# A change to a kernel

A Trainium2 kernel in Tile. Each change is traced through the code before it is run; then its result is given, and at the end why.

## The inputs

From the reference program:

~~~python
D_MODEL = 1024
BATCH = 1
SEQ = 128
DEPTH = 2
DEC_BATCH = 1
DEC_SEQ = 512
PAST_LEN = 128
N_GROUPS = 4
GROUP_W = D_MODEL // N_GROUPS
HEAD_DIM = 64
CONV_CH = GROUP_W
CONV_WIDTH = 3
SGU_W = GROUP_W
SGU_HEADS = SGU_W // HEAD_DIM
CHUNK = 128
MLA_HEADS = 4
MLA_NOPE = 64
MLA_ROPE = 32
MLA_V = GROUP_W // MLA_HEADS
MLA_Q_LORA = D_MODEL // 4
MLA_KV_LORA = D_MODEL // 8
SWA_HEADS = GROUP_W // HEAD_DIM
SWA_KV_HEADS = 2
SWA_GROUP = SWA_HEADS // SWA_KV_HEADS
SWA_WINDOW = 128
SWA_BLOCK = 128
Q_BLOCK = 128
MLP_HIDDEN = 4 * D_MODEL
GRID_W = 64
ROPE_THETA = 10000.0
EPS = 1e-6
N_MOD = 6
IN_COLS = 3 * CONV_CH + 2 * SGU_W + MLA_Q_LORA + MLA_KV_LORA + MLA_ROPE + (SWA_HEADS + 2 * SWA_KV_HEADS) * HEAD_DIM
MLA_SCALE = (MLA_NOPE + MLA_ROPE) ** -0.5
SWA_SCALE = HEAD_DIM ** -0.5
NEG_INF = -1e30
kernel_name = 'hybrid_flow_prefix_step'
~~~

The reference program's inputs, by name, type and shape:

~~~text
x_prompt: float32 [1, 128, 1024]
x_sample: float32 [1, 512, 1024]
cache_mla_ckv: float32 [1, 2, 128, 128]
cache_mla_kpe: float32 [1, 2, 128, 32]
cache_swa_k: float32 [1, 2, 128, 2, 64]
cache_swa_v: float32 [1, 2, 128, 2, 64]
c: float32 [1, 1024]
c_ctx: float32 [1024]
w_ada: float32 [2, 1024, 6144]
b_ada: float32 [2, 6144]
norm1: float32 [2, 1024]
norm2: float32 [2, 1024]
w_in: float32 [2, 1024, 2208]
conv_w: float32 [2, 3, 256]
sgu_norm: float32 [2, 256]
sgu_w: float32 [2, 4, 128, 128]
sgu_b: float32 [2, 4, 128]
mla_q_norm: float32 [2, 256]
mla_w_q_up: float32 [2, 256, 384]
mla_kv_norm: float32 [2, 128]
mla_w_kv_up: float32 [2, 128, 512]
swa_sink: float32 [2, 4]
w_out: float32 [2, 1024, 1024]
mlp_w1: float32 [2, 1024, 4096]
mlp_w2: float32 [2, 4096, 1024]
final_norm: float32 [1024]
~~~

## The kernel

This version passes the check below. Parts that the changes do not touch are left out, as marked.

~~~python
from contextlib import ExitStack
import numpy as np
import concourse.bass as bass
import concourse.tile as tile
from concourse import mybir
from concourse._compat import with_exitstack
from concourse.masks import make_identity
F32 = mybir.dt.float32
F32R = mybir.dt.float32r
BF16 = mybir.dt.bfloat16
AF = mybir.ActivationFunctionType
ALU = mybir.AluOpType
AX = mybir.AxisListType
PSUM = bass.MemoryType.PSUM
D = 1024
KT = 8
LAT = 512
CTX = 128
TOK = LAT + CTX
DEPTH = 2
HID = 4096
EPS = 1e-6
MLA_SCALE = 96 ** -0.5
SWA_SCALE = 0.125
GELU_C = 0.044715
K_FIRST = (0, 1, 2, 3, 6, 7, 4, 5)
K_PAIRS = (0, 4, 1, 5, 2, 6, 3, 7)
NB = 4
C1 = ((1, 1),)
C2 = ((1, 1, 0), (1, 0, 0), (1, 1, 0), (1, 0, 0), (1, 0, 0), (1, 0, 0), (1, 0, 0), (1, 0, 0), (0, 1, 0))
GELU_S = float(np.sqrt(2.0 / np.pi))
HALVES = ((0, 384), (384, 256))
HT = TOK // 2
REGIONS = (((0, 384, 0),), ((384, 128, 0), (512, 128, 1)))
U_SQ, U_SK, U_AC, U_AX, U_AB = 0, 2, 3, 5, 7
U_W1 = 9
U_W2 = 41
N_UNITS = 73
V_BADA, V_N1, V_N2, V_QN, V_CW, V_SB, V_END = 0, 48, 56, 64, 66, 72, 76
R_KV, R_SG, R_SINK, R_END = 0, 128, 384, 388
@with_exitstack
def step_kernel(ctx, tc, xT, wf, wt, wt3, wo1, wo2, wq, wkvs, wada, wnat, wnat2, vec, rows, fnorm, cvec, cache, kpec,
                masks, rope_s, rope_q, rope_k, o_y, o_ckv, o_kpe, o_k, o_v):
    nc = tc.nc
    const = ctx.enter_context(tc.tile_pool(name="const", bufs=1))
    pool_a = ctx.enter_context(tc.tile_pool(name="pa", bufs=12))
    pool_b = ctx.enter_context(tc.tile_pool(name="pb", bufs=6))
    pool_p = ctx.enter_context(tc.tile_pool(name="pp", bufs=5))
    rawp = ctx.enter_context(tc.tile_pool(name="raw", bufs=3))
    hlp = ctx.enter_context(tc.tile_pool(name="hl", bufs=4))
    t2 = ctx.enter_context(tc.tile_pool(name="t2", bufs=3))
    sm = ctx.enter_context(tc.tile_pool(name="sm", bufs=2))
    mm = ctx.enter_context(tc.tile_pool(name="mm", bufs=2, space=PSUM))
    fl = ctx.enter_context(tc.tile_pool(name="fl", bufs=2, space=PSUM))
    s2 = ctx.enter_context(tc.tile_pool(name="s2", bufs=2, space=PSUM))
    phase = {}
    def open_phase(name, **pools):
        phase["stack"] = ExitStack()
        for key, bufs in pools.items():
            phase[key] = phase["stack"].enter_context(
                tc.tile_pool(name=f"{key}_{name}", bufs=bufs, reuse_waits="tile"))
    def close_phase():
        phase.pop("stack").close()
    uid = [0]
    def nm(s):
        uid[0] += 1
        return f"{s}_{uid[0]}"
    turn = [0]
    def bank(s="bk", which=None):
        if which is None:
            which = turn[0]
            turn[0] ^= 1
        return (mm, fl)[which].tile([128, 512], F32, tag=("mm", "fl")[which], name=nm(s))
    def bank2(s="bk2"):
        return s2.tile([128, 2, 512], F32, tag="s2", name=nm(s))
    def ta(shape, s, dt=F32R):
        return pool_a.tile(shape, dt, tag="a", name=nm(s))
    def tb(shape, s, dt=F32R):
        return pool_b.tile(shape, dt, tag="b", name=nm(s))
    def tp(shape, s):
        return pool_p.tile(shape, F32, tag="p", name=nm(s))
    def tt(shape, s, dt=F32R):
        return phase["pt"].tile(shape, dt, tag="t", name=nm(s))
    def pair():
        return [ta([128, 2, TOK], "y") for _ in range(2)]
    def tmp2(shape, s):
        return t2.tile(shape, F32, tag="t2", name=nm(s))
    def f(ap):
        return ap.bitcast(F32)
    x = const.tile([128, KT, TOK], F32, name="x")
    cb = const.tile([128, 2, D], F32, name="cb")
    cs = const.tile([128, 2, KT], F32, name="cs")
    nc.sync.dma_start(out=cs, in_=cvec)
    vecs = []
    for l in range(DEPTH):
        vecs.append(const.tile([128, V_END], F32, name=f"vec{l}"))
# ... lines 97 to 99 left out
    ident = const.tile([128, 128], F32, name="ident")
    make_identity(nc, ident)
    ones = const.tile([128, 1], F32, name="ones")
    nc.vector.memset(ones, 1.0)
    mhalf = const.tile([128, 8], F32, name="mhalf")
    nc.gpsimd.memset(mhalf, -0.5)
    fn = const.tile([128, KT], F32, name="fn")
    def late_consts():
        nc.sync.dma_start(out=vecs[1], in_=vec[1])
        nc.sync.dma_start(out=fn, in_=fnorm)
    ce = const.tile([128, 2, KT], F32, name="ce")
# ... lines 111 to 114 left out
    def broadcast_c():
        for g in range(2):
            for j in range(2):
                ps = bank("cb")
                for i in range(4):
                    k = 4 * j + i
                    nc.tensor.matmul(ps[:, 128 * i:128 * (i + 1)], lhsT=cs[:, g, k:k + 1].to_broadcast([128, 128]),
                                     rhs=ident, start=True, stop=True)
                nc.scalar.copy(cb[:, g, 512 * j:512 * (j + 1)], ps)
    modt = [const.tile([128, 2, 48], F32, name=f"mod{l}") for l in range(DEPTH)]
    mods = [[modt[l][:, g, :] for g in range(2)] for l in range(DEPTH)]
    gains = [[[const.tile([128, KT], F32, name=f"gain{l}{g}{n}") for n in range(2)] for g in range(2)]
             for l in range(DEPTH)]
    def ada_tile(l, ct, pool=None):
        raw = pool([128, D], "adaw", F32) if pool else rawp.tile([128, D], F32, tag="raw", name=nm("adaw"))
        nc.sync.dma_start(out=raw, in_=wada[l, ct])
        junk = bank2("junk").rearrange("p a b -> p (a b)")
        for g in range(2):
            nc.vector.tensor_tensor_reduce(
                out=raw if g else junk, in0=raw, in1=cb[:, g, :], op0=ALU.mult, op1=ALU.add, scale=1.0,
                scalar=vecs[l][:, V_BADA + ct:V_BADA + ct + 1], accum_out=mods[l][g][:, ct:ct + 1])
        v, k = divmod(ct, KT)
        if v in (1, 4):
            gain(l, v // 4, k, 1)
    def gain(l, n, k, w):
        base, c0 = (V_N1, V_N2)[n], (KT, 4 * KT)[n] + k
        for g in range(2):
            nc.vector.scalar_tensor_tensor(
                out=gains[l][g][n][:, k:k + w], in0=mods[l][g][:, c0:c0 + w], scalar=1.0,
                in1=vecs[l][:, base + k:base + k + w], op0=ALU.add, op1=ALU.mult)
    class AdaRows:
        def __init__(self, k0, nk):
            self.k0, self.nk = k0, nk
            self.ps = bank2("adar") if nk == 4 else bank("adar").rearrange("p (v n) -> p v n", v=2)
        def step(self, k, raw):
            w = 128 * self.nk
            for v in range(2):
                nc.tensor.matmul(self.ps[0:2, v, :], lhsT=cs[:, :, k], rhs=raw[:, w * v:w * v + w],
                                 start=(k == 0 and (v == 0 or self.nk == 4)),
                                 stop=(k == KT - 1 and (v == 1 or self.nk == 4)))
# ... lines 155 to 170 left out
    def ada_stream():
        for v in range(2, 6):
            for k in range(KT):
                yield 0, v * KT + k
        for ct in range(48):
            yield 1, ct
    ada_it = ada_stream()
    def ada_steps(n, pool=None):
        for _ in range(n):
            t = next(ada_it, None)
            if t is not None:
                ada_tile(*t, pool)
    def load_unit(src, n=1024):
        raw = rawp.tile([128, 1024], F32, tag="raw", name=nm("raw"))
        nc.sync.dma_start(out=raw[:, :n], in_=src)
        hl = hlp.tile([128, 2, 1024], F32R, tag="hl", name=nm("hl"))
        nc.scalar.copy(hl[:, 0, :n], raw[:, :n])
        nc.vector.tensor_sub(hl[:, 1, :n], raw[:, :n], f(hl[:, 0, :n]))
        return hl
    def transpose(out, src):
        nc.tensor.transpose(out, src, ident)
    def mm3(out, lhs, rhs, start, stop, more=False):
        nc.tensor.matmul(out, lhsT=lhs[0], rhs=rhs[0], start=start, stop=False, skip_group_check=more)
        nc.tensor.matmul(out, lhsT=lhs[0], rhs=rhs[1], start=False, stop=False, skip_group_check=more)
        nc.tensor.matmul(out, lhsT=lhs[1], rhs=rhs[0], start=False, stop=stop, skip_group_check=more)
    def split(h_out, l_out, src):
        nc.scalar.copy(h_out, src)
        nc.vector.tensor_sub(l_out, src, f(h_out))
    class Norm:
        def __init__(self):
            self.rb = None
            self.s = tp([128, TOK], "ss")
        def add(self, k, t0, n):
            if k == 0:
                nc.scalar.activation(self.s[:, t0:t0 + n], x[:, k, t0:t0 + n], AF.Square)
                return
            sq = tmp2([128, 384], "sq")
            nc.scalar.activation(sq[:, :n], x[:, k, t0:t0 + n], AF.Square)
            nc.vector.tensor_add(self.s[:, t0:t0 + n], self.s[:, t0:t0 + n], sq[:, :n])
        def start(self):
            for k in range(KT):
                for t0, n in HALVES:
                    self.add(k, t0, n)
            self.rb = tp([128, TOK], "rbs")
            for half in range(2):
                rb = self.rstd(half)
                t0, n = HALVES[half]
                nc.scalar.copy(self.rb[:, t0:t0 + n], rb[:, :n])
        def rstd(self, half):
            t0, n = HALVES[half]
            nt = n // 128
            two = bank2("rb")
            rb, ps = two[:, 0, :], two[:, 1, :]
            for i in range(nt):
                nc.tensor.matmul(ps[:, i:i + 1], lhsT=self.s[:, t0 + 128 * i:t0 + 128 * (i + 1)],
                                 rhs=ones, start=True, stop=True)
            st = sm.tile([128, 2, 4], F32, tag="nst", name=nm("nst"))
# ... lines 228 to 235 left out
    def first_modulate():
        h = [ta([128, 2, TOK], "h") for _ in range(KT)]
        ar = AdaRows(0, 4)
        norm = Norm()
        broadcast_c()
        norm.start()
        for k in range(KT):
            raw = (tb if k % 2 == 0 or k >= 6 else tt)([128, D], "adan", F32)
            nc.sync.dma_start(out=raw, in_=wnat[k])
            ar.step(k, raw)
        ts = [None] * KT
        for i in range(3):
            two = ta([128, 2, TOK], "xr", F32)
            ts[2 * i], ts[2 * i + 1] = two[:, 0, :], two[:, 1, :]
        ts[6], ts[7] = tp([128, TOK], "xr"), tp([128, TOK], "xr")
        for k in range(KT):
            nc.vector.tensor_mul(ts[k], x[:, k, :], norm.rb)
        ar.finish()
        for k in (6, 7):
            ada_tile(0, k, tb)
            ada_tile(0, KT + k, tb)
        ar = AdaRows(4, 2)
        for k in range(0, KT, 2):
            raw = tb([128, 2, 512], "adan", F32)
            nc.sync.dma_start(out=raw, in_=wnat2[:, k:k + 2, :])
            for i in range(2):
                ar.step(k + i, raw[:, i, :])
        ar.finish()
        for k in K_FIRST:
            t = ts[k]
            for t0, n, g in ((0, LAT, 0), (LAT, CTX, 1)):
                nc.scalar.activation(t[:, t0:t0 + n], t[:, t0:t0 + n], AF.Identity,
                                     scale=gains[0][g][0][:, k:k + 1], bias=mods[0][g][:, k:k + 1])
            nc.scalar.copy(h[k][:, 0, :], t)
            nc.vector.tensor_sub(h[k][:, 1, :], t, f(h[k][:, 0, :]))
        late_consts()
        return h
    class Modulate:
        def __init__(self, norm, l, which):
            self.norm, self.l, self.which, self.sh = norm, l, which, (0, 24)[which]
            self.h, self.rb = [None] * KT, [None] * 2
            self.hf = None
        def step(self, half, k):
            if half == 0:
                self.h[k] = ta([128, 2, TOK], "h")
            if k == 0:
                self.rb[half] = self.norm.rstd(half)
            b0 = HALVES[half][0]
            t = tmp2([128, 384], "mt")
            for t0, n, g in REGIONS[half]:
                o = t0 - b0
                nc.vector.scalar_tensor_tensor(
                    out=t[:, o:o + n], in0=x[:, k, t0:t0 + n], scalar=gains[self.l][g][self.which][:, k:k + 1],
                    in1=self.rb[half][:, o:o + n], op0=ALU.mult, op1=ALU.mult)
            for t0, n, g in REGIONS[half]:
                o = t0 - b0
                shift = mods[self.l][g][:, self.sh + k:self.sh + k + 1]
                hh = self.h[k][:, 0, t0:t0 + n]
                nc.scalar.activation(hh, t[:, o:o + n], AF.Identity, bias=shift)
                if self.hf is not None:
                    nc.scalar.activation(self.hf[k % 4][:, k // 4, t0:t0 + n], t[:, o:o + n], AF.Identity,
                                         bias=shift)
                nc.vector.scalar_tensor_tensor(
                    out=self.h[k][:, 1, t0:t0 + n], in0=t[:, o:o + n], scalar=shift,
                    in1=f(hh), op0=ALU.add, op1=ALU.subtract)
    class Final:
        def __init__(self, norm):
            self.norm, self.rb, self.h = norm, [None] * 2, None
        def step(self, half, k):
            t0, n = HALVES[half]
            if k == 0:
                self.rb[half] = self.norm.rstd(half)
            if k % 2 == 0:
                self.y = ta([128, 2, 384], "yo", F32)
            nc.vector.scalar_tensor_tensor(out=self.y[:, k % 2, :n], in0=x[:, k, t0:t0 + n], scalar=fn[:, k:k + 1],
                                           in1=self.rb[half][:, :n], op0=ALU.mult, op1=ALU.mult)
            if k % 2:
                (nc.sync if k % 4 == 1 else nc.scalar).dma_start(out=o_y[:, k - 1:k + 1, t0:t0 + n],
                                                                 in_=self.y[:, :, :n])
    class Blocks(Modulate):
        def keep(self):
            self.hf = [cb.rearrange("p a b -> p (a b)")[:, :2 * TOK].rearrange("p (a b) -> p a b", a=2)]
            self.hf += [tb([128, 2, TOK], "hf", F32) for _ in range(3)]
        def sums(self, s):
            if s == 0:
                self.op = {k: [None] * 4 for k in ("b11", "b21", "b22", "t1", "t2", "t3", "t4")}
            op = self.op
            if s % 2 == 0:
                t3 = phase["me"].tile([128, 2, 2, HT], F32R, tag="t3", bufs=1, name=nm("t3")) if s else \
                    tb([128, 2, 2, HT], "t3")
                for k, two in (("t2", ta([128, 2, 2, HT], "t2")), ("t3", t3), ("t1", ta([128, 2, 2, HT], "t1"))):
                    op[k][s], op[k][s + 1] = two[:, 0], two[:, 1]
            h1, h2 = self.h[s], self.h[4 + s]
            op["b11"][s], op["b21"][s], op["b22"][s] = h1[:, :, :HT], h2[:, :, :HT], h2[:, :, HT:]
            op["t4"][s] = h1[:, :, HT:]
            fx = self.hf[s]
            b11, b12, b21, b22 = fx[:, 0, :HT], fx[:, 0, HT:], fx[:, 1, :HT], fx[:, 1, HT:]
            t3, t2_ = tmp2([128, HT], "t3"), tmp2([128, HT], "t2")
            nc.vector.tensor_sub(t3, b12, b22)
            nc.vector.tensor_sub(b12, b11, b12)
            nc.vector.tensor_add(t2_, b22, b12)
            nc.vector.tensor_sub(b21, b21, t2_)
            for k, src in (("t2", t2_), ("t3", t3), ("t1", b12), ("t4", b21)):
                split(op[k][s][:, 0, :], op[k][s][:, 1, :], src)
    def act(h, k, t0, n):
        return h[k][:, 0, t0:t0 + n], h[k][:, 1, t0:t0 + n]
    def gate_add(ps, m, half, l, gate, norm):
        b0 = HALVES[half][0]
        for t0, n, g in REGIONS[half]:
            nc.vector.scalar_tensor_tensor(
                out=x[:, m, t0:t0 + n], in0=ps[:, t0 - b0:t0 - b0 + n],
                scalar=mods[l][g][:, gate + m:gate + m + 1], in1=x[:, m, t0:t0 + n],
                op0=ALU.mult, op1=ALU.add)
        if norm is not None:
            norm.add(m, *HALVES[half])
    def layer(l, h, next_norm, nxt):
        vl = vecs[l]
        lay = phase["lay"]
        wide = tt([128, 768], "wide", F32)
        nc.sync.dma_start(out=wide, in_=masks)
        msk = lay.tile([128, 768], BF16, tag="msk", name=nm("msk"))
        nc.vector.tensor_copy(msk, wide)
        row = lay.tile([128, R_END], F32, tag="row", name=nm("row"))
        nc.sync.dma_start(out=row, in_=rows[l].partition_broadcast(128))
        nsink = lay.tile([128, 4], F32, tag="nsink", name=nm("nsink"))
        nc.vector.tensor_scalar_mul(nsink, row[:, R_SINK:R_SINK + 4], -1.0)
        sink = row[:, R_SINK:R_SINK + 4]
        def tm_block(srcs, kn, cols, evac):
            seq = (0, 1, 3, 2) if l == 0 else (0, 1, 2, 3)
            us = {i: load_unit(srcs[i], kn * cols) for i in seq}
            ks = [i * kn + k for i in seq for k in range(kn)]
            if l == 0:
                ada_steps(4, tt)
            for tiles in ((0, 1, 2), (3, 4)):
                if len(tiles) == 3:
                    pss = {t: bank("tm") for t in tiles}
                else:
                    two = bank2("tm")
                    pss = {t: two[:, i, :] for i, t in enumerate(tiles)}
                for i in seq:
                    u = us[i]
                    for t in tiles:
                        for k in range(kn):
# ... lines 379 to 384 left out
        st = lay.tile([128, 3, 8], F32, tag="st", name=nm("st"))
        rstd = lay.tile([128, 3, 8], F32, tag="rstd", name=nm("rstd"))
        def tm_rstd(kind, tiles, width, pre=1.0):
            a, b = tiles[0], tiles[-1] + 1
            nc.vector.tensor_scalar(out=st[:, kind, a:b], in0=st[:, kind, a:b], scalar1=pre / width,
                                    scalar2=EPS, op0=ALU.mult, op1=ALU.add)
            nc.gpsimd.tensor_tensor(out=rstd[:, kind, a:b], in0=st[:, kind, a:b], in1=mhalf[:, a:b], op=ALU.pow)
        def sumsq(kind, t, src):
            junk = tmp2([128, 256], "junk")
            nc.scalar.activation(junk[:, :src.shape[-1]], src, AF.Square, accum_out=st[:, kind, t:t + 1])
# ... lines 395 to 425 left out
        def gelu2(out, ps):
            a = tmp2([128, 256], "ga")
            nc.scalar.activation(a, ps, AF.Square)
            nc.vector.scalar_tensor_tensor(out=a, in0=a, scalar=1.0 / GELU_C, in1=ps, op0=ALU.add, op1=ALU.mult)
            nc.scalar.activation(a, a, AF.Tanh, scale=GELU_S * GELU_C)
            nc.vector.scalar_tensor_tensor(out=out, in0=a, scalar=1.0, in1=ps, op0=ALU.add, op1=ALU.mult)
# ... lines 432 to 446 left out
        kl = lay.tile([128, 2, TOK], F32R, tag="kx", name=nm("kl")) if stacked else None
        HN = (slice(0, 64), slice(64, 128))
        def split_k(o, n, src):
            if not stacked:
                split(kw[:, 0, o:o + n], kw[:, 1, o:o + n], src)
                return
            for i in range(2):
                nc.scalar.copy(kw[HN[i], i, o:o + n], src[HN[i]])
                nc.vector.tensor_sub(kl[HN[i], i, o:o + n], src[HN[i]], f(kw[HN[i], i, o:o + n]))
        def both_halves():
            for t in (kw, kl) if stacked else ():
                for i in range(2):
                    nc.gpsimd.dma_start(out=t[HN[1 - i], i, :], in_=t[HN[i], i, :])
        def split_q(q, src):
            if not stacked:
                split(q[:, 0, 0:LAT], q[:, 1, 0:LAT], src)
                return
            for i in range(2):
                nc.scalar.copy(q[HN[i], i, 0:LAT], src[HN[i]])
                nc.vector.tensor_sub(q[HN[1 - i], i, 0:LAT], src[HN[i]], f(q[HN[i], i, 0:LAT]))
        vw = tb([128, 5, 2, 2, 64], "vw")
        vctx = lay.tile([128, 128], F32, tag="vctx", name=nm("vctx"))
# ... lines 469 to 490 left out
        tm_block([wt3[l, i] for i in range(4)], 2, 288, evac_q)
        ws = load_unit(wkvs[l, :, 512:1024], 512)
        wsH, wsL = (ws[:, s, 0:512].rearrange("p (h q) -> p h q", h=4) for s in range(2))
        for hd in range(4):
            if hd % 2 == 0:
                two = bank2("sgu")
            ps = two[:, hd % 2, :]
            d0 = 64 * hd
            mm3(ps[:, :320], (wsH[:, hd, :], wsL[:, hd, :]),
                (vhl[0][:, :, d0:d0 + 64], vhl[1][:, :, d0:d0 + 64]), True, True)
            nc.vector.scalar_tensor_tensor(
                out=u_t[:, :, d0:d0 + 64], in0=ps[:, :320].rearrange("p (t d) -> p t d", t=5),
                scalar=vl[:, V_SB + hd:V_SB + hd + 1], in1=u_t[:, :, d0:d0 + 64],
                op0=ALU.add, op1=ALU.mult)
        fillers = [wf[l, U_SK], wf[l, U_SQ], wf[l, U_SQ + 1]]
        fillers += [wf[l, un + c] for c in range(2) for un in (U_AC, U_AX, U_AB)] + [wo1[l, m] for m in range(8)]
        loaded = []
        def next_unit():
            while fillers and len(loaded) < 2:
                src = fillers.pop(0)
                loaded.append(load_unit(src, src.shape[-1]))
            return loaded.pop(0)
        def fm_tile():
# ... lines 514 to 523 left out
            if l == 0:
                ada_steps(1)
            return out
        def run(gen):
            for _ in gen:
                pass
# ... lines 530 to 534 left out
        xc = lay.tile([128, 3, 128], F32, tag="xc", name=nm("xc"))
# ... lines 536 to 557 left out
        def sgu_fm():
            for c in range(2):
                for t0, n in HALVES:
                    ps = bank("sgut", 1)
                    for i in range(n // 128):
                        transpose(ps[:, 128 * i:128 * (i + 1)], u_t[:, t0 // 128 + i, 128 * c:128 * (c + 1)])
                    yield
                    nc.scalar.activation(y_sgu[c][:, 0, t0:t0 + n], ps[:, :n], AF.Copy, scale=0.5)
                    nc.vector.scalar_tensor_tensor(
                        out=y_sgu[c][:, 1, t0:t0 + n], in0=ps[:, :n], scalar=0.5,
                        in1=f(y_sgu[c][:, 0, t0:t0 + n]), op0=ALU.mult, op1=ALU.subtract)
        y_conv = pair()
        cbuf = [None] * 4
        def conv_c(c):
            pc = yield from fm_tile()
            t, y = tt([128, TOK], "ct", F32), tp([128, TOK], "cy")
            cbuf[2 * c], cbuf[2 * c + 1] = t, y
            for (t0, n), ps in zip(HALVES, pc):
                nc.scalar.copy(t[:, t0:t0 + n], ps[:, :n])
        def conv_x(c):
            t, y = cbuf[2 * c], cbuf[2 * c + 1]
            px = yield from fm_tile()
            for (t0, n), ps in zip(HALVES, px):
                nc.vector.tensor_mul(t[:, t0:t0 + n], t[:, t0:t0 + n], ps[:, :n])
            w = vl[:, V_CW + 3 * c:V_CW + 3 * c + 3]
            nc.scalar.activation(y, t, AF.Copy, scale=w[:, 1:2])
            for a, b in ((0, LAT), (LAT, TOK)):
                nc.vector.scalar_tensor_tensor(out=y[:, a + 1:b], in0=t[:, a:b - 1], scalar=w[:, 0:1],
                                               in1=y[:, a + 1:b], op0=ALU.mult, op1=ALU.add)
                nc.vector.scalar_tensor_tensor(out=y[:, a:b - 1], in0=t[:, a + 1:b], scalar=w[:, 2:3],
                                               in1=y[:, a:b - 1], op0=ALU.mult, op1=ALU.add)
        def conv_b(c):
            y = cbuf[2 * c + 1]
            pb = yield from fm_tile()
            for (t0, n), ps in zip(HALVES, pb):
                nc.vector.tensor_mul(y[:, t0:t0 + n], y[:, t0:t0 + n], ps[:, :n])
            split(y_conv[c][:, 0, :], y_conv[c][:, 1, :], y)
        y_swa = pair()
        RNG = ((0, 3), (0, 4), (1, 4), (2, 3))
        MSK = (384, 128, 128, 0)
        ORDER = ((0, 1, 2, 3), (2, 3, 4, 1))
        def finish(pv, dst, kt, r0, q0, n):
            yt = tmp2([128, 256], "yt")
            r = slice(r0, r0 + 64)
            nc.scalar.copy(yt[0:64, :n], pv[64:128, :n])
            nc.vector.tensor_add(yt[r, :n], pv[0:64, :n], yt[0:64, :n])
            split(dst[kt][r, 0, q0:q0 + n], dst[kt][r, 1, q0:q0 + n], yt[r, :n])
        PS, PTS = {}, {}
        def swa_front(i):
            hq, hf = divmod(i, 2)
            n, g = divmod(hq, 2)
            r = slice(64 * n, 64 * n + 64)
            S = bank2("S")
            P = PS[i] = [tp([128, 512], "P") for _ in range(2)]
            a = sm.tile([128, 4, 2], F32, tag="as", name=nm("as"))
            for j in range(2):
                c = 2 * hf + j
                k0, kn = RNG[c]
                w = 128 * kn
                if stacked:
                    for t in (kw, kl):
                        nc.tensor.matmul(S[:, j, :w], lhsT=qw[g][:, n, 128 * c:128 * c + 128],
                                         rhs=t[:, n, 128 * k0:128 * k0 + w], start=t is kw, stop=t is kl)
                    continue
                mm3(S[:, j, :w], (qw[g][r, 0, 128 * c:128 * c + 128], qw[g][r, 1, 128 * c:128 * c + 128]),
                    (kw[r, 0, 128 * k0:128 * k0 + w], kw[r, 1, 128 * k0:128 * k0 + w]), True, True)
            for j in range(2):
                c = 2 * hf + j
                w = 128 * RNG[c][1]
                nc.vector.tensor_tensor_reduce(
# ... lines 628 to 637 left out
        def swa_back(i):
            hq, hf = divmod(i, 2)
            n, g = divmod(hq, 2)
            P = PS.pop(i)
            PT = [tt([128, 2, 2, 256], "PT") for _ in range(2)]
            kts = ORDER[hf]
            for b in range(2):
                ps = bank("pt", 0)
                for i in range(2):
                    kt = kts[2 * b + i]
                    js = [j for j in range(2) if 0 <= kt - RNG[2 * hf + j][0] < RNG[2 * hf + j][1]]
                    for jj, j in enumerate(js):
                        lk = kt - RNG[2 * hf + j][0]
                        transpose(ps[:, 256 * i + 128 * jj:256 * i + 128 * jj + 128],
                                  P[j][:, 128 * lk:128 * lk + 128])
# ... lines 653 to 657 left out
            seq = [(0, 0), (1, 0), (0, 1), (1, 1), (0, 3), (1, 3), (1, 2), (0, 2)]
            for z, (s, i) in enumerate(seq):
                kt = kts[i]
                q0, qn = (0, 256) if i < 3 else ((128, 128) if hf == 0 else (0, 128))
                lhs = vw[:, kt, n, :, :].rearrange("p s d -> p (s d)") if s == 0 else vw[:, kt, n, 0, :]
                nc.tensor.matmul(pv[0:128 if s == 0 else 64, q0:q0 + qn], lhsT=lhs, rhs=PT[i // 2][:, s, i % 2, :qn],
                                 start=(z == 0), stop=(z == len(seq) - 1))
            finish(pv, y_swa, n, 64 * g, 256 * hf, 256)
        def ctx_softmax(S, P, snk):
            a = sm.tile([128, 4, 4], F32, tag="ac", name=nm("ac"))
# ... lines 668 to 685 left out
        def ctx_transpose(P):
            ps = bank("ptc", 0)
            for i in range(4):
                transpose(ps[:, 128 * i:128 * i + 128], P[:, i, :])
            nc.scalar.copy(P.rearrange("p a b -> p (a b)"), ps)
        def swa_ctx_front():
            S2 = bank2("sc")
            S = [S2[:, i // 2, 128 * (i % 2):128 * (i % 2) + 128] for i in range(4)]
            for hq in range(4):
                n, g = divmod(hq, 2)
                r = slice(64 * n, 64 * n + 64)
                nc.tensor.matmul(S[hq], lhsT=xc[r, g, :], rhs=xc[r, 2, :], start=True, stop=True)
            P = PS["ctx"] = tt([128, 4, 128], "pc", F32)
            ctx_softmax(S, P, True)
            yield
        def swa_ctx_back():
            P = PS.pop("ctx")
            ctx_transpose(P)
            yield
            pv = bank("pvc", 0).rearrange("p (n q) -> p n q", n=4)
            for hq in range(4):
                n, g = divmod(hq, 2)
                nc.tensor.matmul(pv[64 * g:64 * g + 64, n, :], lhsT=vctx[:, 64 * n:64 * n + 64],
                                 rhs=P[:, hq, :], start=True, stop=True)
            for n in range(2):
                split(y_swa[n][:, 0, LAT:], y_swa[n][:, 1, LAT:], pv[:, n, :])
        def out_tile(m, half, parts, nrm):
            t0, n = HALVES[half]
            ps = bank("out", 1)
            for i, (k, u, c0) in enumerate(parts):
                mm3(ps[:, :n], (u[:, 0, c0:c0 + 128], u[:, 1, c0:c0 + 128]), act(ys, k, t0, n),
                    i == 0, i == len(parts) - 1)
            gate_add(ps, m, half, l, 16, nrm)
        def parts1(u):
            return [(k, u, 128 * k) for k in range(6)]
        def out1(m):
            parts = parts1(next_unit())
            out_tile(m, 0, parts, None)
            if m < NB:
                yield
                out_tile(m, 1, parts, None)
            if l == 0 and m < 3:
                ada_steps(1)
        up = {}
        cqT = [ta([128, 2, TOK], "cqT") for _ in range(2)]
        def mla_cq():
            for c in range(2):
                for t0, n in HALVES:
                    ps = bank("cqt", 0)
                    for i in range(n // 128):
                        transpose(ps[:, 128 * i:128 * (i + 1)], cq[:, t0 // 128 + i, 128 * c:128 * (c + 1)])
                    g = vl[:, V_QN + c:V_QN + c + 1]
                    nc.scalar.activation(cqT[c][:, 0, t0:t0 + n], ps[:, :n], AF.Copy, scale=g)
                    nc.vector.scalar_tensor_tensor(
                        out=cqT[c][:, 1, t0:t0 + n], in0=ps[:, :n], scalar=g, in1=f(cqT[c][:, 0, t0:t0 + n]),
                        op0=ALU.mult, op1=ALU.subtract)
                    yield
        ckvT = ta([128, 2, TOK], "ckvT")
        ckx = lay.tile([128, 2, 128], F32R, tag="ckx", name=nm("ckx"))
        qx = lay.tile([128, 4, 128], F32, tag="qx", name=nm("qx"))
        vm = [ta([128, 5, 2, 2, 64], "vm") for _ in range(2)]
        vmx = lay.tile([128, 256], F32, tag="vmx", name=nm("vmx"))
        kk = [tb([128, 2, TOK], "kk") for _ in range(2)]
        NOPE = (slice(0, 64), slice(64, 128))
        ROPE = (slice(64, 128), slice(0, 64))
# ... lines 751 to 831 left out
        def mla_front(i):
            hd, hf = divmod(i, 2)
            ke, qq = kk[hd % 2], qqs[hd]
            P = PS[i] = [tp([128, TOK], "Pm") for _ in range(2)]
            a = sm.tile([128, 4, 2], F32, tag="as", name=nm("as"))
            for j in range(2):
                c = 2 * hf + j
                S = bank2("S")
                for z in range(2):
# ... lines 841 to 849 left out
        def mla_back(i):
            hd, hf = divmod(i, 2)
            P = PS.pop(i)
            PT = [tt([128, 2, 2, 256], "PTm") for _ in range(3)]
# ... lines 854 to 866 left out
            seq = [(s, kt) for kt in range(4) for s in range(2)] + [(1, 4), (0, 4)]
            for z, (s, kt) in enumerate(seq):
                v = vm[hd // 2][:, kt, hd % 2]
                lhs = v.rearrange("p s d -> p (s d)") if s == 0 else v[:, 0, :]
                nc.tensor.matmul(pv[0:128 if s == 0 else 64, 0:256], lhsT=lhs, rhs=PT[kt // 2][:, s, kt % 2, :],
                                 start=(z == 0), stop=(z == len(seq) - 1))
            finish(pv, y_mla, hd // 2, 64 * (hd % 2), 256 * hf, 256)
        def mla_ctx_front():
            S = bank2("sc")[:, 0, :].rearrange("p (h k) -> p h k", h=4)
            for hd in range(4):
                nc.tensor.matmul(S[:, hd, :], lhsT=qx[:, hd, :], rhs=kx[:, hd, :], start=True, stop=True)
            P = PS["ctx"] = tp([128, 4, 128], "pc")
            ctx_softmax(S, P, False)
            yield
        def mla_ctx_back():
            P = PS.pop("ctx")
            ctx_transpose(P)
            yield
            pv = bank("pvc", 0).rearrange("p (n q) -> p n q", n=4)
            for hd in range(4):
                r0 = 64 * (hd % 2)
                nc.tensor.matmul(pv[r0:r0 + 64, hd // 2, :], lhsT=vmx[:, 64 * hd:64 * hd + 64],
                                 rhs=P[:, hd, :], start=True, stop=True)
            for n in range(2):
                split(y_mla[n][:, 0, LAT:], y_mla[n][:, 1, LAT:], pv[:, n, :])
        qqs = [None] * 4
        def q_pair(pair):
            for i in range(2):
                qqs[2 * pair + i] = (tb if pair == 0 else ta)([128, 2, LAT], "qq")
            yield from mla_q(pair, qqs[2 * pair:2 * pair + 2])
        y_mla = []
        def side():
            yield from qk(1)
            yield
            for c in range(2):
                yield from conv_c(c)
                yield
                yield from conv_x(c)
                yield
                yield from conv_b(c)
                yield
            yield from sgu_fm()
        def pairs(fronts, backs, fill, counts):
            run(fronts[0])
            for i, back in enumerate(backs):
                if i + 1 < len(fronts):
                    run(fronts[i + 1])
                n = counts[i % len(counts)]
                for z in range(len(n)):
                    for _ in range(n[z]):
                        next(fill, None)
                    next(back, None)
                run(back)
        def load_up():
            up["kv"] = load_unit(wkvs[l, :, 0:512], 512)
            up["q"] = load_unit(wq[l])
        run(qk(2))
        run(qk(0))
# ... lines 925 to 929 left out
        rk2 = lay.tile([128, 2 * TOK], F32, tag="kx", name=nm("kx"))
# ... lines 931 to 938 left out
        def side2():
            for m in range(8):
                yield from out1(m)
                yield
        def second():
            run(mla_k(1))
            run(q_pair(1))
            yield from mla_front(4)
# ... lines 947 to 950 left out
        norm2 = Norm()
        blocks = l == DEPTH - 1
        mod = Blocks(norm2, l, 1)
        uo = [load_unit(wo2[l, i]) for i in range(2)]
        def parts2(m):
            return [(6 + k, uo[m // 4], 512 * k + 128 * (m % 4)) for k in range(2)]
        def out2(m, half, parts):
            out_tile(m, half, parts, norm2)
        for m in range(8):
            out2(m, 0, parts2(m))
        for m in range(NB):
            out2(m, 1, parts2(m))
        done = 0
        for m in range(NB, 8):
            out2(m, 1, parts1(load_unit(wo1[l, m], 768)) + parts2(m))
            while m > NB and done * (7 - NB) < 6 * (m - NB):
                if done == 0 and blocks:
                    mod.keep()
                mod.step(0, K_PAIRS[done])
                done += 1
        mod.step(0, K_PAIRS[6])
        mod.step(0, K_PAIRS[7])
        close_phase()
        if blocks:
            open_phase(f"mlp{l}", me=1)
        me = phase.get("me")
        class Pair:
            def __init__(self, p, u=None):
                self.p = p
                pool = (lambda: me.tile([128, 2, TOK], F32R, tag="u", bufs=2, name=nm("u"))) if p % 3 == 0 \
                    else (lambda: tb([128, 2, TOK], "u"))
                self.u = u or [pool(), pool()]
                self.r, self.q = [None] * 2, [None] * 2
            def plain(self, us, i, half, tail=None):
                t0, n = HALVES[half]
                ps = bank("w1")
                u, ui = us[i], self.u[i]
                for z, k in enumerate(K_PAIRS):
                    mm3(ps[:, :n], (u[:, 0, 128 * k:128 * (k + 1)], u[:, 1, 128 * k:128 * (k + 1)]),
                        act(mod.h, k, t0, n), z == 0, z == KT - 1)
                r, q = tp([128, 384], "rr")[:, :n], tp([128, 384], "rq")[:, :n]
                hh = ui[:, 0, t0:t0 + n]
                nc.scalar.activation(r, ps[:, :n], AF.Relu)
                nc.scalar.activation(hh, r, AF.Square)
                nc.scalar.activation(q, r, AF.Square)
                nc.vector.tensor_sub(ui[:, 1, t0:t0 + n], q, f(hh))
            def load(self):
                self.raw = []
                for i in range(2):
                    raw = rawp.tile([128, 2, 512], F32, tag="raw", name=nm("raw"))
                    nc.sync.dma_start(out=raw, in_=wf[l, U_W1 + 2 * self.p + i].rearrange("p (a b) -> p a b", a=2))
                    self.raw.append(raw)
            def hl(self, src, n=2):
                t = hlp.tile([128, 2, 2, 512], F32R, tag="hl", name=nm("hl"))
                split(t[:, 0, :n], t[:, 1, :n], src)
                return t
            def w1(self):
                self.wa = self.hl(self.raw[0])
            def w2(self):
                r1, r2 = self.raw
                s23 = me.tile([128, 2, 512], F32, tag="s", bufs=2, name=nm("s"))
                s14 = me.tile([128, 2, 512], F32, tag="s", bufs=2, name=nm("s"))
                nc.vector.tensor_add(s14[:, 0], r2[:, 0], r2[:, 1])
                nc.vector.tensor_add(s23[:, 0], r1[:, 0], s14[:, 0])
                nc.vector.tensor_add(s23[:, 1], r1[:, 0], r2[:, 0])
                nc.vector.tensor_add(s14[:, 1], r1[:, 1], s23[:, 0])
                self.ws23 = self.hl(s23)
                self.ws14 = self.hl(s14)
                self.w22 = self.hl(r2[:, 1:2], 1)
            def mul(self, ps, w, i, op, start):
                for s in range(4):
                    c = slice(128 * s, 128 * s + 128)
                    b = mod.op[op][s]
                    mm3(ps, (w[:, 0, i, c], w[:, 1, i, c]), (b[:, 0, :], b[:, 1, :]), start and s == 0, s == 3,
                        not start)
            def first(self):
                self.a = bank("qa")[:, :HT]
                self.mul(self.a, self.wa, 0, "b11", True)
                self.q1 = me.tile([128, HT], F32, tag="q1", bufs=1, name=nm("q1"))
                nc.scalar.copy(self.q1, self.a)
            def second(self):
                self.mul(self.a, self.wa, 1, "b21", False)
                self.r[0] = tp([128, TOK], "rr")
                nc.scalar.activation(self.r[0][:, :HT], self.a, AF.Relu)
            def square(self, i):
                r, u = self.r[i], self.u[i]
                nc.scalar.activation(u[:, 0, :], r, AF.Square)
                nc.scalar.activation(r, r, AF.Square)
                nc.vector.tensor_sub(u[:, 1, :], r, f(u[:, 0, :]))
            def rest(self):
                bv = bank("qb")[:, :HT]
                cd = bank2("qcd")
                c, d = cd[:, 0, :HT], cd[:, 1, :HT]
                self.mul(bv, self.ws23, 0, "t2", True)
                v, w = tmp2([128, HT], "V"), tmp2([128, HT], "W")
                nc.vector.tensor_sub(v, bv, self.q1)
                self.mul(c, self.ws23, 1, "t3", True)
# ... lines 1048 to 1051 left out
                self.r[1] = r1
                nc.vector.tensor_sub(r1[:, HT:], w, d)
                self.mul(c, self.w22, 0, "t4", False)
                nc.vector.tensor_add(r1[:, :HT], c, v)
                nc.scalar.activation(r1, r1, AF.Relu)
                self.square(1)
                self.mul(d, self.ws14, 1, "b22", False)
                nc.vector.tensor_sub(r0[:, HT:], d, v)
                nc.scalar.activation(r0[:, HT:], r0[:, HT:], AF.Relu)
                self.square(0)
        def full(p):
            x_ = Pair(p)
            x_.load()
            x_.w1()
            x_.w2()
            x_.first()
            x_.rest()
            return x_.u
        def two_plain(j):
            get = ta if j % 2 == 0 else tb
            two = [Pair(2 * j + i, [get([128, 2, TOK], "u") for _ in range(2)]) for i in range(2)]
            for i in range(4):
                w = load_unit(wf[l, U_W1 + 4 * j + i])
                for half in range(2):
                    two[i // 2].plain([w, w], i % 2, half)
                if l == 0:
                    ada_steps((2, 2, 2, 1)[i] if j == 1 else 1)
            return two[0].u + two[1].u
        def mlp2_tile(ut, u, m, half, nrm):
            t0, n = HALVES[half]
            ps = bank("w2")
            for k in range(4):
                c0 = 256 * k + 128 * (m % 2)
                mm3(ps[:, :n], (u[:, 0, c0:c0 + 128], u[:, 1, c0:c0 + 128]), act(ut, k, t0, n), k == 0, k == 3)
            gate_add(ps, m, half, l, 40, nrm)
        def mlp2(j, ut, first=None):
            if j < 7:
                for i in range(4):
                    u = first if i == 0 and first else load_unit(wf[l, U_W2 + 4 * j + i])
                    for m in (2 * i, 2 * i + 1):
                        for half in range(2):
                            mlp2_tile(ut, u, m, half, None)
                    if l == 0:
                        ada_steps(1)
            else:
                us = [load_unit(wf[l, U_W2 + 4 * j + i]) for i in range(4)]
                for m in range(8):
                    mlp2_tile(ut, us[m // 2], m, 0, next_norm)
                for m in range(8):
                    mlp2_tile(ut, us[m // 2], m, 1, next_norm)
                    if m >= 2:
                        nxt.step(0, m - 2)
                for half, k in ((0, 6), (0, 7)) + tuple((1, k) for k in range(KT)):
                    nxt.step(half, k)
        head = [Pair(p, None if blocks else [ta([128, 2, TOK], "u") for _ in range(2)]) for p in range(2)]
        ws = [load_unit(wf[l, U_W1 + i]) for i in range(4)]
        for half in range(2):
            for i in range(4):
                head[i // 2].plain(ws[2 * (i // 2):2 * (i // 2) + 2], i % 2, half)
                if half == 0 and i == 0:
                    for k in K_PAIRS:
                        mod.step(1, k)
        us = head[0].u + head[1].u
        if blocks:
            first = load_unit(wf[l, U_W2])
            for s in range(4):
                mod.sums(s)
            mlp2(0, us, first)
            us = full(2) + full(3)
            for j in range(1, 8):
                if j < 7:
                    nxt_us = full(2 * j + 2)
                mlp2(j, us)
                if j < 7:
                    us = nxt_us + full(2 * j + 3)
            close_phase()
            del phase["me"]
        else:
            for j in range(8):
                cur = us
                if j < 7:
                    us = two_plain(j + 1)
                mlp2(j, cur)
    open_phase("mix0", lay=1, pt=3)
    h = first_modulate()
    for l in range(DEPTH):
        if l:
            open_phase(f"mix{l}", lay=1, pt=3)
        norm = Norm()
        nxt = Modulate(norm, l + 1, 0) if l + 1 < DEPTH else Final(norm)
        layer(l, h, norm, nxt)
        h = nxt.h
def _rope(dim):
    rows = LAT // 64
    row = np.repeat(np.arange(rows, dtype=np.float32), 64)
    col = np.tile(np.arange(64, dtype=np.float32), rows)
    half = dim // 2
    inv = (np.float32(10000.0) ** (-np.arange(0, half, 2, dtype=np.float32) / np.float32(half))).astype(np.float32)
    ar, ac = row[:, None] * inv[None], col[:, None] * inv[None]
    ang = np.concatenate([ar, ar, ac, ac], axis=-1)
    sign = np.ones(dim, np.float32)
    q = dim // 4
    sign[0:q] = -1
    sign[2 * q:3 * q] = -1
    return np.cos(ang).astype(np.float32), (np.sin(ang) * sign).astype(np.float32)
def _fm(v):
    return np.swapaxes(v.reshape(v.shape[:-1] + (-1, 128)), -1, -2)
def _units(w, kts, cols):
    return w.reshape(kts, 128, cols).transpose(1, 0, 2).reshape(128, kts * cols)
def _pack(inp):
# ... lines 1162 to 1166 left out
    ab, ac, ax, u, v, cq, ckv, kpe, sq, sk, sv = np.split(
        w_in, np.cumsum([256, 256, 256, 256, 256, 256, 128, 32, 256, 128]), axis=-1)
    wf = np.empty((DEPTH, N_UNITS, 128, 1024), np.float32)
    wt = np.empty((DEPTH, 2, 4, 128, 768), np.float32)
    wt3 = np.empty((DEPTH, 4, 128, 576), np.float32)
# ... lines 1172 to 1175 left out
    for l in range(DEPTH):
        s4 = sq[l].reshape(D, 2, 2, 64)
        for g in range(2):
            wf[l, U_SQ + g] = _units(s4[:, :, g, :].reshape(D, 128), KT, 128)
        wf[l, U_SK] = _units(sk[l], KT, 128)
        for i in range(2):
            s = slice(128 * i, 128 * i + 128)
            wf[l, U_AC + i] = _units(ac[l][:, s], KT, 128)
            wf[l, U_AX + i] = _units(ax[l][:, s], KT, 128)
            wf[l, U_AB + i] = _units(ab[l][:, s], KT, 128)
        w = inp["w_out"][l]
        w = np.concatenate([w[0:512], w[768:1024], w[512:768]])
# ... lines 1188 to 1191 left out
        for m in range(32):
            wf[l, U_W1 + m] = _units(inp["mlp_w1"][l][:, 128 * m:128 * m + 128], KT, 128)
        for j in range(8):
            for i in range(4):
                wf[l, U_W2 + 4 * j + i] = _units(
                    inp["mlp_w2"][l][512 * j:512 * j + 512, 256 * i:256 * i + 256], 4, 256)
        b0 = np.concatenate([u[l], ckv[l]], axis=-1)
# ... lines 1199 to 1213 left out
        wkvs[l, :, 512:] = inp["sgu_w"][l].transpose(2, 0, 1).reshape(128, 512)
    a["wo1"], a["wo2"], a["wf"], a["wt"], a["wt3"], a["wq"], a["wkvs"] = wo1, wo2, wf, wt, wt3, wq, wkvs
    wa = inp["w_ada"][0].reshape(KT, 128, 6, D)
    a["wnat"] = c(wa[:, :, 0:2, 0:512].reshape(KT, 128, D))
# ... lines 1218 to 1230 left out
    a["kpec"] = c(np.tile(inp["cache_mla_kpe"][0].transpose(0, 2, 1), (1, 4, 1)))
# ... lines 1232 to 1248 left out
_ORDER = ["xT", "wf", "wt", "wt3", "wo1", "wo2", "wq", "wkvs", "wada", "wnat", "wnat2", "vec", "rows", "fnorm", "cvec", "cache", "kpec",
          "masks", "rope_s", "rope_q", "rope_k"]
_OUTS = [(128, KT, TOK), (DEPTH, 128, 128), (DEPTH, 128, 32), (DEPTH, 128, 128), (DEPTH, 128, 128)]
def kernel(**inputs):
# ... lines 1253 to 1257 left out
    for name in _ORDER:
        arr = packed[name]
        arrays[f"in_{name}"] = arr
        args.append(nc.dram_tensor(f"in_{name}", arr.shape, mybir.dt.from_np(arr.dtype), kind="ExternalInput").ap())
    for i, shape in enumerate(_OUTS):
        args.append(nc.dram_tensor(f"out_{i}", shape, F32, kind="ExternalOutput").ap())
# ... lines 1264 to 1272 left out
~~~

## The check

Each version is built for the chip and then run in the instruction-level simulator with its race detector on. The run must end, and the outputs must be finite and agree with the reference within bounds. A version can fail by a data race, a semaphore race, a deadlock, NaN or inf, wrong values, a read of memory that it has not written, or a refusal by the build. The simulator fills memory that was never written with NaN and refuses most reads of bytes that still belong to an earlier tile. Tile gives a tile its slot at its first write; tiles of one tag take their slots in the order in which the code first writes them, while other ready work may be reordered; a deadlock over slots is found when the kernel is built.

## Change 1, to the kernel above

~~~diff
--- before.py
+++ after.py
@@ -328,8 +328,14 @@
             h1, h2 = self.h[s], self.h[4 + s]
             op["b11"][s], op["b21"][s], op["b22"][s] = h1[:, :, :HT], h2[:, :, :HT], h2[:, :, HT:]
             op["t4"][s] = h1[:, :, HT:]
-            fx = self.hf[s]
-            b11, b12, b21, b22 = fx[:, 0, :HT], fx[:, 0, HT:], fx[:, 1, :HT], fx[:, 1, HT:]
+            if self.hf is None:
+                two = hlp.tile([128, 2, TOK], F32, tag="hl", name=nm("hf"))
+                fx = [two[:, z, :] for z in range(2)]
+                for z, hz in enumerate((h1, h2)):
+                    nc.vector.tensor_add(fx[z], f(hz[:, 0, :]), f(hz[:, 1, :]))
+            else:
+                fx = [self.hf[s][:, z, :] for z in range(2)]
+            b11, b12, b21, b22 = fx[0][:, :HT], fx[0][:, HT:], fx[1][:, :HT], fx[1][:, HT:]
             t3, t2_ = tmp2([128, HT], "t3"), tmp2([128, HT], "t2")
             nc.vector.tensor_sub(t3, b12, b22)
             nc.vector.tensor_sub(b12, b11, b12)
@@ -971,13 +977,13 @@
         mod.step(0, K_PAIRS[6])
         mod.step(0, K_PAIRS[7])
         close_phase()
-        if blocks:
-            open_phase(f"mlp{l}", me=1)
-        me = phase.get("me")
+        open_phase(f"mlp{l}", me=1)
+        me = phase["me"]
+        J0 = 1 if blocks else 6
         class Pair:
             def __init__(self, p, u=None):
                 self.p = p
-                pool = (lambda: me.tile([128, 2, TOK], F32R, tag="u", bufs=2, name=nm("u"))) if p % 3 == 0 \
+                pool = (lambda: me.tile([128, 2, TOK], F32R, tag="u", bufs=2, name=nm("u"))) if (p - J0 + 1) % 3 == 0 \
                     else (lambda: tb([128, 2, TOK], "u"))
                 self.u = u or [pool(), pool()]
                 self.r, self.q = [None] * 2, [None] * 2
@@ -1074,8 +1080,7 @@
                 w = load_unit(wf[l, U_W1 + 4 * j + i])
                 for half in range(2):
                     two[i // 2].plain([w, w], i % 2, half)
-                if l == 0:
-                    ada_steps((2, 2, 2, 1)[i] if j == 1 else 1)
+                ada_steps((2, 2, 2, 1)[i] if j == 1 else (2, 1, 1, 1)[i])
             return two[0].u + two[1].u
         def mlp2_tile(ut, u, m, half, nrm):
             t0, n = HALVES[half]
@@ -1092,7 +1097,7 @@
                         for half in range(2):
                             mlp2_tile(ut, u, m, half, None)
                     if l == 0:
-                        ada_steps(1)
+                        ada_steps((2, 1, 1, 1)[i] if j < J0 - 1 else 0)
             else:
                 us = [load_unit(wf[l, U_W2 + 4 * j + i]) for i in range(4)]
                 for m in range(8):
@@ -1112,26 +1117,23 @@
                     for k in K_PAIRS:
                         mod.step(1, k)
         us = head[0].u + head[1].u
-        if blocks:
-            first = load_unit(wf[l, U_W2])
-            for s in range(4):
-                mod.sums(s)
-            mlp2(0, us, first)
-            us = full(2) + full(3)
-            for j in range(1, 8):
-                if j < 7:
-                    nxt_us = full(2 * j + 2)
-                mlp2(j, us)
-                if j < 7:
-                    us = nxt_us + full(2 * j + 3)
-            close_phase()
-            del phase["me"]
-        else:
-            for j in range(8):
-                cur = us
-                if j < 7:
-                    us = two_plain(j + 1)
-                mlp2(j, cur)
+        for j in range(J0 - 1):
+            cur = us
+            us = two_plain(j + 1)
+            mlp2(j, cur)
+        first = load_unit(wf[l, U_W2 + 4 * (J0 - 1)])
+        for s in range(4):
+            mod.sums(s)
+        mlp2(J0 - 1, us, first)
+        us = full(2 * J0) + full(2 * J0 + 1)
+        for j in range(J0, 8):
+            if j < 7:
+                nxt_us = full(2 * j + 2)
+            mlp2(j, us)
+            if j < 7:
+                us = nxt_us + full(2 * j + 3)
+        close_phase()
+        del phase["me"]
     open_phase("mix0", lay=1, pt=3)
     h = first_modulate()
     for l in range(DEPTH):
~~~

### Trace

1. The hunks, in the diff's order.
   - `sums`: when `self.hf is None`, an F32 `[128, 2, TOK]` tile of tag `hl` is filled by two Vector adds of the h halves. Otherwise `hf[s]` is sliced as before.
   - The phase `mlp{l}` opens in both layers, and `J0 = 1 if blocks else 6`.
   - `Pair` chooses tag `u` of `me` by `(p - J0 + 1) % 3`.
   - `two_plain`: `ada_steps` gets 7 steps for j == 1 and otherwise `(2, 1, 1, 1)`.
   - `mlp2`: `ada_steps` gets `(2, 1, 1, 1)` for `j < J0 - 1`, otherwise 0.
   - The driver runs plain blocks for `range(J0 - 1)`, then `sums`, then `full` from `2 * J0` in both layers.

2. Does layer 1 keep its behaviour? `J0 = 1` gives `(p - 1 + 1) % 3 = p % 3`, and `range(0)` is empty. `first` loads `U_W2 + 0`, then come `mlp2(0)`, `full(2) + full(3)` and `range(1, 8)`. `mod.keep()` has set `hf`, so the old slices are taken. Layer 1 is the same program, except for what it inherits from layer 0.

3. Layer 0, `pool_a`, 12 slots. `mod.h` holds 8 and head holds 4. `two_plain(1)` uses tb, (2) ta, (3) tb, (4) ta, (5) tb. The ta tiles of j = 2 come after `mlp2(0)` has read head, and those of j = 4 after `mlp2(2)`. `sums` comes after `mlp2(4)`, the last reader of the ta tiles of j = 4. It takes two ta at s = 0 and two at s = 2, so 8 + 4 = 12. This closes.

4. Layer 0, `pool_b`, 6 slots. `two_plain(5)` holds 4 and `t3` at s = 0 makes 5. `mlp2(5)` reads the four. Pairs 12 and 13 give (7, 8) % 3 = 1, 2, hence tb four times: 5 with `t3`. Pair 14 gives 9 % 3 = 0, hence the two `u` slots of `me`. Pair 15 gives 1, hence tb, after `mlp2(6, us)` has read 12 and 13. Its two first writes wait only on work issued earlier. There is no cycle.

5. The end of layer 0: `nxt.step(0, ...)` takes eight ta tiles in `mlp2(7)`. By then `full(15)` has read `b11`, `t2`, `t1` and the rest for the last time, and the operands of `mlp2(7)` lie in `me` and `pb`. All 12 slots can come free. This closes by `us = nxt_us + full(2 * j + 3)` preceding `mlp2(7, us)`.

6. The new `hl` tile: 2 × 640 × 4 = 5120 bytes in a slot of 8192. `first` holds one of four `hl` slots, and the four `hf` tiles rotate through the other three. Their last readers are the subs and splits of their own trip, which depend on nothing later. Each add has two SBUF inputs over the same 128 partitions, so the quadrants agree. `f(hz[:, 0, :])` and `f(hz[:, 1, :])` were written by `mod.step(0, ...)` and `mod.step(1, ...)` for every k. The high part plus the residual restores the value that the passing code kept, up to the residual's rounding.

7. Phase space: `me` in layer 0 needs u 10240, t3 5120, s 8192 and q1 1280 bytes, as in layer 1, after the mix phase closes. Layer 0's `del phase["me"]` is followed by reassignment when the phase `mlp1` opens. PSUM: `Norm.rstd` holds a `bank2` until the second half of `mod.step` ends, which precedes `sums`. `rest` then takes one bank and one `bank2`. The `r0` and `r1` lines of `rest` are partly left out, and layer 1 runs them already.

8. Ada supply: does the stream still end? `ada_stream` yields 4 × 8 = 32 tiles for layer 0 and 48 for layer 1, so 80. Nothing else printed writes `mods[1]`.

9. Steps before the MLP, printed: `ada_steps(4, tt)` per `tm_block` in layer 0. `wt` has two groups and `wt3` one, so three calls and 12, though two of the calls stand in left-out lines. `fm_tile` adds one for each of the nine units before `wo1` (SK, SQ twice, six conv): 9. `out1` adds 3 for `m < 3`. The sum is 24.

10. Is 24 believable? `mod.step` needs v = 3 and v = 4 of layer 0, so v = 2, 3, 4 are 24 tiles, which the sum meets exactly. `(2, 2, 2, 1)` then gives 31 before `mlp2(0)`, and its first step after i = 0 gives 32, enough for gates 40 to 47. A left-out `ada_steps` call cannot be excluded, but both constants fit 24.

11. MLP supply before the change: 7 + 6 × 4 = 31 from `two_plain`, and 7 × 4 = 28 from `mlp2`. 24 + 59 = 83, at least 80.

12. MLP supply after it: `two_plain(1)` gives 7, and j = 2 to 5 give 4 × 5 = 20. `mlp2(0)` to `mlp2(4)` give 5 × 5 = 25, and `mlp2(5)` and later give 0. That is 52, and 24 + 52 = 76. `full` calls no `ada_steps`, and `two_plain` never runs in layer 1. Four tiles are missing: l = 1, ct = 44 to 47.

13. Who reads them? `gate_add(ps, m, half, l, 40, nrm)` in layer 1 uses `mods[l][g][:, 40 + m]`, so m = 4 to 7 read columns 44 to 47 of `modt[1]`. Those bytes of a `const` tile have no writer and no earlier tile. They hold the NaN fill. The multiply in `scalar_tensor_tensor` puts NaN into x for m = 4 to 7 in `mlp2(0)` of layer 1, then into the norm and `o_y`.

14. Could this show otherwise? The tile itself has a slot from its other columns, so the build has no reason to refuse it, and no earlier tile's bytes are read. The symptom is NaN. With 28 or more steps before the MLP the stream would just finish (28 + 52 = 80), and the left-out lines leave that open.

15. Weighing: slots, tags, banks and the rebuilt operand all close. The one fault found is the supply, 76 of 80 by the printed calls, and it holds on every schedule. The forecast is NaN from the unwritten gates of layer 1; the doubt is a left-out `ada_steps` call.

Verdict before the run: it produces NaN or inf (chance of passing: 36 in 100).

### Result

The version read memory that it had not written, or went out of bounds.

~~~text
RuntimeError: Attempt to read data for sbuf tensor mod1_115 (id: 17) accessed memory that's uninitialized
~~~

## Trying a fix

Steps 12 and 13 found it: `mod1_115` is `modt[1]`, whose columns 44 to 47 get no `ada_tile` because the stream stops at 76 of 80. Four more steps must fall in layer 0, before `keep` overwrites `cb`; `mlp2(5)` and `mlp2(6)` can supply them.

~~~diff
--- before.py
+++ after.py
@@ -1098,5 +1098,5 @@
                             mlp2_tile(ut, u, m, half, None)
                     if l == 0:
-                        ada_steps((2, 1, 1, 1)[i] if j < J0 - 1 else 0)
+                        ada_steps((2, 1, 1, 1)[i] if j < J0 - 1 else 1)
             else:
                 us = [load_unit(wf[l, U_W2 + 4 * j + i]) for i in range(4)]
~~~

`mlp2(5)` adds four steps, so 76 becomes 80, and `mlp2(6)` offers four spare ones that `next(ada_it, None)` absorbs. Each step takes a `raw` slot and a `bank2` between blocks, where no earlier `full` or `sums` still needs one. The remaining risk lies in what the stop hid: layer 1 after the missing gates, and the accuracy of the rebuilt operands in layer 0. A pass is likely. Chance of passing: 86 in 100.

The patched version passed the check.

The run confirms that the stream now suffices and that no second fault stood behind it; the patched version was not run on a chip. The patch cures the fault and gives up the zero steps from `mlp2(5)` on. "must fall in layer 0" is too strong: layer 1 before `mod.keep()` would do. Raising the tuple for `j < J0 - 1` is another place.

## Why change 1 failed

The rule comes from the message: a Vector instruction's read of SBUF bytes that nothing has written, as here, is refused, and layer 1's gates come last in `ada_stream`. Before the change, 24 + 59 = 83 steps covered the stream, with `two_plain` and `mlp2` running theirs through nearly the whole MLP.

A chip would be harmed too, by the code: no instruction computes those gates, so whatever the bytes hold would scale the MLP output (not run).

The trace in hindsight. The cause and the tile were right, but the symptom was not. Steps 12 and 13 decided it.

Step 13 is right about the readers but goes on to put NaN into x, the norm and `o_y`, which the run never reached. Step 14 says "The symptom is NaN", and step 15 says "The forecast is NaN". The simulator reported "accessed memory that's uninitialized", so it stopped at the read.

Steps 9 and 10 rested on left-out lines for two `tm_block` calls and for `fm_tile`. The failing run settles the doubt in step 14: fewer than 28 steps come before the MLP, or the stream would have finished. The 24 tiles that `mod.step` needs by then give the lower bound. So one to four tiles were missing. The message names the tile and not its columns, and the count of four in step 12, with columns 44 to 47, rests on the printed calls. The patched version leaves the slots, tags and the rebuilt `hf` operand as they were, and it passed.

To carry over. When a change replaces loop bodies that also advance a shared generator such as `ada_it`, add up all its remaining calls against the number of items it yields, and find who reads the last ones.
